# A change to a kernel

A Trainium2 kernel in raw Bass. Each change is traced through the code before it is run; then its result is given, and at the end why.

## The inputs

From the reference program:

~~~python
D_MODEL = 2048
BATCH = 1
SEQ = 256
DEPTH = 2
CHUNK = 64
D_MIX = D_MODEL
N_MIXERS = 4
GROUP_W = D_MIX // N_MIXERS
LRU_HEADS = 4
LRU_BLOCK = GROUP_W // LRU_HEADS
LRU_CONV = 4
LRU_C = 8.0
SCONV_W = 3
GLA_HEADS = 4
GLA_DK = GROUP_W // (2 * GLA_HEADS)
GLA_DV = GROUP_W // GLA_HEADS
GLA_RANK = 16
GLA_TAU = 16.0
ATT_HEADS = 4
ATT_HD = GROUP_W // ATT_HEADS
ATT_PREV_CHUNKS = 8
ATT_BAND = ATT_PREV_CHUNKS + 1
REL_CLIP = 256
N_GROUPS = 4
EXPERTS_PER_GROUP = 4
N_EXPERTS = N_GROUPS * EXPERTS_PER_GROUP
TOP_K = 2
D_EXPERT = D_MODEL // 4
LN_EPS = 1e-5
RMS_EPS = 1e-6
DN_ALPHA = (2 * DEPTH) ** 0.25
DN_BETA = (8 * DEPTH) ** -0.25
IN_SPLITS = (GROUP_W, GROUP_W,
             GROUP_W, GROUP_W, GROUP_W,
             GLA_HEADS * GLA_DK, GLA_HEADS * GLA_DK, GROUP_W, GROUP_W, GLA_RANK,
             GROUP_W, GROUP_W, GROUP_W)
D_IN = sum(IN_SPLITS)
SPLIT_POINTS = tuple(int(p) for p in np.cumsum(IN_SPLITS)[:-1])
~~~

The reference program's inputs, by name, type and shape:

~~~text
x: float32 [1, 256, 2048]
ln0_g: float32 [2048]
ln0_b: float32 [2048]
w_in: float32 [2, 2048, 5648]
conv_a_w: float32 [2, 4, 512]
conv_a_b: float32 [2, 512]
lru_wa: float32 [2, 4, 128, 128]
lru_ba: float32 [2, 512]
lru_wx: float32 [2, 4, 128, 128]
lru_bx: float32 [2, 512]
lru_lam: float32 [2, 512]
conv_b_w: float32 [2, 3, 512]
gla_wa2: float32 [2, 16, 256]
gla_ba2: float32 [2, 256]
gla_norm_w: float32 [2, 512]
att_rel_bias: float32 [2, 4, 513]
w_out: float32 [2, 2048, 2048]
ln1_g: float32 [2, 2048]
ln1_b: float32 [2, 2048]
w_rg: float32 [2, 2048, 4]
b_rg: float32 [2, 4]
w_re: float32 [2, 2048, 16]
b_re: float32 [2, 16]
w_gate: float32 [2, 16, 2048, 512]
w_up: float32 [2, 16, 2048, 512]
w_down: float32 [2, 16, 512, 2048]
ln2_g: float32 [2, 2048]
ln2_b: float32 [2, 2048]
~~~

## The kernel

This version passes the check below. Parts that the changes do not touch are left out, as marked.

~~~python
from contextlib import ExitStack
import numpy as np
import concourse.bass as bass
from concourse import mybir
F32 = mybir.dt.float32
I32 = mybir.dt.int32
U32 = mybir.dt.uint32
ALU = mybir.AluOpType
ACT = mybir.ActivationFunctionType
AX = mybir.AxisListType
P = 128
BLK = 64
# ... lines 13 to 19 left out
C_A = 4096
RANK = 16
ROWS = {"conv_a_w": (0, 16), "conv_a_b": (16, 4), "lru_ba": (20, 4), "lru_bx": (24, 4), "lru_lam": (28, 4),
        "conv_b_w": (32, 12), "gla_ba2": (44, 2), "gla_norm_w": (46, 4)}
NROWS = 50
class Signal:
    def __init__(self, sem, per_layer):
        self.sem, self.per_layer = sem, per_layer
    def at(self, layer, k):
        return layer * self.per_layer + k
def trunk(nc, x, ln0_g, ln0_b, w_in, conv_a_w, conv_a_b, lru_wa, lru_ba, lru_wx, lru_bx, lru_lam, conv_b_w,
          gla_wa2, gla_ba2, gla_norm_w, att_rel_bias, w_out, ln1_g, ln1_b, w_rg, b_rg, w_re, b_re,
          w_gate, w_up, w_down, ln2_g, ln2_b, out):
    _, T, D = x.shape
    L, E = w_gate.shape[0], w_gate.shape[1]
    F = w_gate.shape[3]
    KD = D // P
    KF = F // P
    NT = T // P
    CH = 64
    NC = T // CH
    HEADS = 4
    G = w_rg.shape[2]
    NR = G + E
# ... lines 44 to 52 left out
    LRU_C, TAU = 8.0, 16.0
    ctx = ExitStack()
    with ctx:
        def sb(name, shape, dt=F32):
            return ctx.enter_context(nc.sbuf_tensor(name, shape, dt))
        def semaphore(name):
            return ctx.enter_context(nc.semaphore(name))
        def signal(name, per_layer):
            return Signal(semaphore(name), per_layer)
# ... lines 62 to 64 left out
        def area(kib, words):
            return arena[:, kib * KB:kib * KB + words]
        def unit(kib):
            return area(kib, 1024)
        def blocks(ap, n):
            return ap.rearrange("p (b t) -> p b t", b=n)
        hT = area(0, KD * T).rearrange("p (k t) -> p k t", k=KD)
        mixT = area(16, KD * T).rearrange("p (k t) -> p k t", k=KD)
        a_qT, a_kT, a_v, a_H = unit(32), unit(36), unit(40), unit(44)
        a_P = blocks(area(48, HEADS * 384), HEADS)
        a_PT = blocks(area(54, HEADS * 384), HEADS)
# ... lines 76 to 84 stand in the diff
        c_sq, c_rs = unit(44), unit(48)
        r_x, r_g, r_u, r_r, r_i = unit(52), unit(56), unit(60), unit(40), unit(76)
# ... lines 87 to 93 stand in the diff
        hot = area(36, 2 * S).rearrange("p (t s) -> p t s", t=NT)
        hotw = area(40, 2 * S).rearrange("p (t s) -> p t s", t=NT)
        xe = area(72, KD * BLK).rearrange("p (k s) -> p k s", k=KD)
        hmid, sgate = area(76, 256), area(77, 256)
# ... lines 98 to 104 stand in the diff
        lo_row, hi_row = sb("lo_row", [1, P]), sb("hi_row", [1, P])
        par = sb("par", [P, L, NROWS])
        cs, csn = sb("cs", [P, L, 4]), sb("csn", [P, L, 4])
        cur, cur_cs = sb("cur", [P, NROWS]), sb("cur_cs", [P, 2, 4])
# ... lines 109 to 115 stand in the diff
        stats = sb("stats", [P, NT, 4, 6])
        mv = sb("mv", [P, NT, 2])
        rstd = sb("rstd", [P, NT, 2])
        nmax, rsum = sb("nmax", [P, 2, HEADS]), sb("rsum", [P, 2, HEADS])
        blast = sb("blast", [P, 8])
        def small(at, shape):
            n = int(np.prod(shape))
            ap = arena[:, 48 * KB + at:48 * KB + at + n]
            if len(shape) == 2:
                return ap.rearrange("p (a b) -> p a b", b=shape[1])
            return ap.rearrange("p (a b c) -> p a b c", b=shape[1], c=shape[2])
        lg = small(0, (NT, NR))
# ... lines 128 to 136 left out
        carry = sb("carry", [P, 1])
        tabi = sb("tabi", [P, 4, 16], I32)
        ps = ctx.enter_context(nc.psum_tensor("ps", [P, 8, 512], F32))
        def banks(b, n):
            return ps[:, b:b + n, :].rearrange("p b n -> p (b n)")
        def slab(slot):
            return ring[:, slot, :].rearrange("p (k n) -> p k n", k=KD)
        def slab_down(slot):
# ... lines 145 to 152 stand in the diff
        gb1_loaded, gb2_loaded = signal("gb1_loaded", 32), signal("gb2_loaded", 32)
        stored = semaphore("stored")
        consts = semaphore("consts")
        par_T, par_ready = semaphore("par_T"), semaphore("par_ready")
        sp_in, sp_exp, cs_ready = semaphore("sp_in"), semaphore("sp_exp"), semaphore("cs_ready")
        var_ready, std_ready, xn_ready = (semaphore(n) for n in ("var_ready", "std_ready", "xn_ready"))
        xnT_done, hT_act, hT_dve = (semaphore(n) for n in ("xnT_done", "hT_act", "hT_dve"))
        h_ready = semaphore("h_ready")
        acc_full = signal("acc_full", 2 * (N_IN + N_OUT))
        z_evac = signal("z_evac", 2 * (N_IN - 1))
        res_add = signal("res_add", 2 * N_OUT)
        att_scores, att_max, att_exp, att_prob = (signal(n, 1) for n in ("att_scores", "att_max", "att_exp", "att_prob"))
        att_pT, att_pTs, att_o, att_done = (signal(n, 1) for n in ("att_pT", "att_pTs", "att_o", "att_done"))
        ca_done, ca_evac, la_done, la_abs, la_ln, bc_ready = (
            signal(n, 1) for n in ("ca_done", "ca_evac", "la_done", "la_abs", "la_ln", "bc_ready"))
        exps_ready, qk_ready, bl_ready, dec_ready = (signal(n, 1) for n in ("exps_ready", "qk_ready", "bl_ready", "dec_ready"))
        ke_T, ke_evac, gsc_done, gsc_evac = (signal(n, 1) for n in ("ke_T", "ke_evac", "gsc_done", "gsc_evac"))
        kv_done, state_ready, go_done, sq_ready, ms_done, ms_sqrt, gla_done = (
            signal(n, 1) for n in ("kv_done", "state_ready", "go_done", "sq_ready", "ms_done", "ms_sqrt", "gla_done"))
        u_ready, gates_done, sig_ready, at_ready, om_ready, mult_ready, lru_done, gates_free = (
# ... lines 173 to 178 stand in the diff
        cur_ready = semaphore("cur_ready")
        gath_done = signal("gath_done", KD)
        gath_act, gath_dve = signal("gath_act", KD // 2), signal("gath_dve", KD // 2)
        xe_ready, gu_done, sg_ready, hm_ready, hmT_done, hmT_ready, y_done, yraw_ready, yt_done, y_evac = (
            semaphore(n) for n in ("xe_ready", "gu_done", "sg_ready", "hm_ready", "hmT_done", "hmT_ready", "y_done",
                                   "yraw_ready", "yt_done", "y_evac"))
        yS_done = signal("yS_done", 16)
        yS_act, yS_dve = signal("yS_act", 8), signal("yS_dve", 8)
        sc_done, ffn_add = signal("sc_done", 2 * N_OUT), signal("ffn_add", 2 * N_OUT)
        block = ctx.enter_context(nc.Block())
        def expert_row(eng, row, e):
            hi = {0: S, 1: T // BLK, 2: 4096}[row]
            return eng.value_load(tabi[0:1, row, bass.ds(e, 1)], min_val=1 if row == 1 else 0, max_val=hi)
        def bank_order(head):
            return (head % 2) * 2 + head // 2
        def block_start(first, j):
            return nc.s_assert_within(first + j * BLK, 0, S, skip_runtime_bounds_check_because=
                                      "a block starts at or before its expert's last slot")
        @block.sync
        def _(sp_eng):
            eng = sp_eng
            def load(l, slab_index, slot, halves):
# ... lines 201 to 207 stand in the diff
                    eng.wait_ge(half_used, l * (2 * (FIRST_E + 3 * E)) + max(2 * s + 2, 4))
                    for i in (1, 0):
                        eng.dma_start(slab(s % SLOTS)[:, 8 * i:8 * i + 8, :], src[:, 8 * i:8 * i + 8, :]
                                      ).then_inc(slab_loaded[s % SLOTS][i], 16)
                for c in range(N_OUT):
                    s = N_IN + c
                    src = w_out[bass.ds(l, 1), :, c * 512:c * 512 + 512].rearrange("o (k p) n -> p (o k) n", p=P)
                    load(l, s, s % SLOTS, [(slab(s % SLOTS)[:, 8 * i:8 * i + 8, :], lambda i=i: src[:, 8 * i:8 * i + 8, :])
                                           for i in range(2)])
                with eng.Fori(0, E) as e:
                    eng.wait_ge(half_used, l * (2 * (FIRST_E + 3 * E)) + 2 * (FIRST_E + 3 * e + 1) + 2)
                    for i in range(2):
                        for m, w in enumerate((w_gate, w_up)):
                            src = w.rearrange("l e d f -> (l e) d f")[bass.ds(l * E + e, 1)].rearrange(
                                "o (p k) n -> p (o k) n", k=KD)
                            eng.dma_start(slab(m)[:, 8 * i:8 * i + 8, :], src[:, 8 * i:8 * i + 8, :]
                                          ).then_inc(slab_loaded[m][i], 16)
                    src = w_down.rearrange("l e f d -> (l e) f d")[bass.ds(l * E + e, 1)].rearrange(
# ... lines 226 to 234 stand in the diff
                eng.memset(t[:], 0.0)
            eng.memset(causal[:], 1.0)
# ... lines 237 to 241 left out
            eng.affine_select(out=ident[:], in_=ident[:], compare_op=ALU.not_equal, fill=1.0, base=0,
                              pattern=[[-1, P]], channel_multiplier=1)
            eng.affine_select(out=anti[:], in_=anti[:], compare_op=ALU.not_equal, fill=1.0, base=-(P - 1),
                              pattern=[[1, P]], channel_multiplier=1)
            eng.affine_select(out=before[:], in_=before[:], compare_op=ALU.is_ge, fill=1.0, base=0,
                              pattern=[[-1, P]], channel_multiplier=1)
            eng.affine_select(out=causal[:], in_=causal[:], compare_op=ALU.is_ge, fill=0.0, base=0,
                              pattern=[[1, P]], channel_multiplier=-1)
            eng.iota(slot_iota[:], pattern=[[1, S]], base=0, channel_multiplier=0,
                     allow_small_or_imprecise_dtypes=True)
            eng.iota(desc[:], pattern=[[-1, 4]], base=4, channel_multiplier=0,
                     allow_small_or_imprecise_dtypes=True)
# ... lines 254 to 281 stand in the diff
            for c in range(0, 8, 2):
                eng.wait_ge(xnT_done, (2 * l + 1 + second) * 8 + c + 1)
                for k in (2 * c, 2 * c + 1):
                    last = eng.activation(hT[:, k, :], ps[:, c, (k % 2) * T:(k % 2) * T + T], ACT.Identity,
                                          bias=cur_ln[:, second, 1, k:k + 1],
                                          scale=cur_ln[:, second, 0, k:k + 1])
# ... lines 288 to 293 stand in the diff
                    eng.dma_start(par_rows[l * NROWS + r0:l * NROWS + r0 + n, :],
                                  ap[l].rearrange("k (b c) -> (k b) c", c=P)).then_inc(par_loaded, 16)
                for name, ap in (("conv_a_b", conv_a_b), ("lru_ba", lru_ba), ("lru_bx", lru_bx), ("lru_lam", lru_lam),
                                 ("gla_ba2", gla_ba2), ("gla_norm_w", gla_norm_w)):
# ... lines 298 to 334 stand in the diff
                def evacuate(s, func=ACT.Copy, scale=1.0):
                    d = dest[W_IN[s][0]]
                    for i in range(2):
                        eng.wait_ge(acc_full.sem, acc_full.at(l, 2 * s + i + 1))
                        eng.activation(d[:, i * 512:i * 512 + 512], ps[:, i, :], func, scale=scale
                                       ).then_inc(z_evac.sem, 1)
                evacuate(0, scale=float(P) ** -0.5)
# ... lines 342 to 345 left out
                for hd in range(HEADS):
                    eng.activation(a_P[:, hd, 0:P], ps[:, 2 + hd, 0:P], ACT.Exp, bias=nmax[:, 0, hd:hd + 1],
                                   accum_out=rsum[:, 0, hd:hd + 1])
                    last = eng.activation(a_P[:, hd, P:384], ps[:, 2 + hd, P:384], ACT.Exp, bias=nmax[:, 1, hd:hd + 1],
                                          accum_out=rsum[:, 1, hd:hd + 1])
                last.then_inc(att_exp.sem, 1)
                evacuate(4)
# ... lines 353 to 359 stand in the diff
                               ).then_inc(att_done.sem, 1)
                eng.wait_ge(la_abs.sem, la_abs.at(l, 1))
                eng.activation(c_t1, c_t1, ACT.Exp)
                eng.drain()
                eng.activation(c_t1, c_t1, ACT.Ln, bias=1.0).then_inc(la_ln.sem, 1)
                eng.wait_ge(bc_ready.sem, bc_ready.at(l, 1))
                eng.activation(c_qd, c_bcum, ACT.Exp, scale=1.0 / TAU)
                eng.activation(c_ki, c_bcum, ACT.Exp, scale=-1.0 / TAU)
                eng.activation(c_ke, c_t1, ACT.Exp, scale=1.0 / TAU)
                eng.activation(blast[:], c_bcum.rearrange("p (n c) -> p n c", c=CH)[:, :, CH - 1], ACT.Exp,
                               scale=1.0 / TAU).then_inc(exps_ready.sem, 1)
                evacuate(6)
                eng.wait_ge(ke_T.sem, ke_T.at(l, 1))
                eng.activation(c_keT.rearrange("p t c -> p (t c)"), ps[:, 3, :], ACT.Copy).then_inc(ke_evac.sem, 1)
# ... lines 374 to 382 left out
                eng.activation(c_rs, c_rs, ACT.Sqrt).then_inc(ms_sqrt.sem, 1)
# ... lines 384 to 394 left out
                for b in range(4):
                    eng.activation(r_t[:, b * T:b * T + T], r_r[:, b * T:b * T + T], ACT.Tanh,
                                   scale=cur_cs[:, 0, b:b + 1])
                eng.drain()
                for b in range(4):
                    last = eng.activation(r_r[:, b * T:b * T + T], r_r[:, b * T:b * T + T], ACT.Exp,
                                          scale=cur_cs[:, 1, b:b + 1])
                last.then_inc(at_ready.sem, 1)
                evacuate(9)
                eng.wait_ge(om_ready.sem, om_ready.at(l, 1))
                eng.activation(r_t, r_t, ACT.Sqrt).then_inc(mult_ready.sem, 1)
# ... lines 406 to 412 stand in the diff
                              ).then_inc(router_loaded.sem, 16)
# ... lines 414 to 419 stand in the diff
                    eng.wait_ge(gath_done.sem, gath_done.at(l, k + 1))
                    eng.activation(xgT[:, k, 0:S], ps[:, k % 8, :], ACT.Identity,
# ... lines 422 to 428 stand in the diff
                    with eng.Fori(0, n) as j:
                        eng.wait_ge(gu_done, g0 + j + 2)
                        eng.activation(sgate, ps[:, 0, 0:256], ACT.Silu).then_inc(sg_ready, 1)
                        eng.wait_ge(hmT_done, g0 + j + 1)
                        eng.activation(hmT.rearrange("p q n -> p (q n)"), ps[:, 1, 0:256], ACT.Copy
                                       ).then_inc(hmT_ready, 1)
# ... lines 435 to 440 stand in the diff
                            last = eng.activation(dst[:, c, :, :, bass.ds(block_start(first, j), BLK)], src[:, c], ACT.Copy)
                        last.then_inc(y_evac, 1)
                for c in range(0, 16, 2):
                    eng.wait_ge(yS_done.sem, yS_done.at(l, c + 1))
                    eng.activation(ySort[:, c // 4, (c % 4) * 512:(c % 4) * 512 + 512], ps[:, c % 8, :], ACT.Copy
# ... lines 446 to 452 stand in the diff
            def turn(n):
                eng.wait_ge(xn_ready, (n + 1) * NT)
                for c in range(8):
                    for k in (2 * c, 2 * c + 1):
                        for t in range(NT):
# ... lines 458 to 471 stand in the diff
                n_load = l * PER_SLOT + s // SLOTS + 1
                eng.wait_ge(slab_loaded[slot][0], 16 * n_load)
                eng.wait_ge(slab_loaded[slot][1], 16 * n_load)
                for i in range(2):
                    if s >= 1:
                        eng.wait_ge(z_evac.sem, z_evac.at(l, 2 * (s - 1) + i + 1))
                    if token_major:
                        for k in range(KD):
                            last = eng.matmul(ps[:, i, :], hT[:, k, i * P:i * P + P], w[:, k, :],
                                              start=(k == 0), stop=(k == KD - 1))
                    else:
                        for b in (2 * i, 2 * i + 1):
                            for k in range(KD):
                                last = eng.matmul(ps[:, i, (b % 2) * T:(b % 2) * T + T], w[:, k, b * P:b * P + P],
                                                  hT[:, k, :], start=(k == 0), stop=(k == KD - 1))
                    last.then_inc(acc_full.sem, 1)
# ... lines 488 to 501 stand in the diff
                        for sbk in range(t + 1):
                            o = ps[:, 2 + hd, (t + sbk) * P:(t + sbk) * P + P]
# ... lines 504 to 512 left out
                for hd in range(HEADS):
                    for c in range(3):
# ... lines 515 to 521 stand in the diff
                eng.wait_ge(att_pTs.sem, att_pTs.at(l, 1))
                eng.wait_ge(ca_evac.sem, ca_evac.at(l, 1))
                eng.wait_ge(z_evac.sem, z_evac.at(l, 6))
                v = blocks(a_v, NT)
                for hd in range(HEADS):
# ... lines 527 to 530 left out
                for b in range(2):
                    last = eng.matmul(ps[:, 2, b * T:b * T + T], c_wa2[:, b * P:b * P + P], c_aT, start=True, stop=True)
# ... lines 533 to 599 left out
                for c in range(N_OUT):
# ... lines 601 to 604 left out
                    for t in range(NT):
# ... lines 606 to 609 left out
                        for i, k in enumerate(order):
                            last = eng.matmul(ps[:, t, :], mixT[:, k, t * P:t * P + P], slab(s % SLOTS)[:, k, :],
                                              start=(i == 0), stop=(i == KD - 1))
                        last.then_inc(acc_full.sem, 1)
                    release()
                turn(2 * l + 1)
# ... lines 616 to 625 stand in the diff
                eng.matmul(ps[:, 1, 16:32], ones[:], M[:, 2, 0, :], start=True, stop=False)
                eng.matmul(ps[:, 1, 16:32], before[:], M[:, 2, 1, :], start=False, stop=True)
# ... lines 628 to 630 left out
                for k in range(KD):
                    if k >= 8:
                        if k % 2 == 0:
                            eng.wait_ge(gath_act.sem, gath_act.at(l, (k - 8) // 2 + 1))
                        else:
                            eng.wait_ge(gath_dve.sem, gath_dve.at(l, (k - 8) // 2 + 1))
                    for t in range(NT):
                        last = eng.matmul(ps[:, k % 8, :], h[:, t, k:D:KD], hot[:, t, :], start=(t == 0), stop=(t == NT - 1))
                    last.then_inc(gath_done.sem, 1)
                eng.wait_ge(gath_act.sem, gath_act.at(l, 8))
                eng.wait_ge(gath_dve.sem, gath_dve.at(l, 8))
# ... lines 642 to 646 left out
                def expert_block(g, e, last_block):
                    n_load = l * PER_SLOT + FIRST_E // SLOTS + e + 1
                    eng.wait_ge(xe_ready, g + 1)
                    for i in range(2):
# ... lines 651 to 657 left out
                        if i == 1:
                            last.then_inc(gu_done, 1)
# ... lines 660 to 678 left out
                    eng.wait_ge(y_evac, g + 1)
# ... lines 680 to 682 left out
                with eng.Fori(0, E) as e:
                    n, g0 = expert_row(eng, 1, e), expert_row(eng, 2, e)
# ... lines 685 to 688 left out
                n, g0 = expert_row(eng, 1, E - 1), expert_row(eng, 2, E - 1)
                eng.wait_ge(y_evac, g0 + n + 1)
# ... lines 691 to 709 left out
                turn(2 * l + 2)
        @block.vector
        def _(eng):
            def tt(o, a, b, op):
# ... lines 714 to 723 stand in the diff
                eng.drain()
                ts(rstd[:, :, 1], mv[:, :, 1], LN_EPS, None, ALU.add).then_inc(var_ready, 1)
                eng.wait_ge(std_ready, n + 1)
                eng.reciprocal(rstd[:, :, 1], rstd[:, :, 0])
# ... lines 728 to 743 stand in the diff
            ts(s0, lam, -1.0, 0.0, ALU.mult, ALU.max)
            eng.scalar_tensor_tensor(s1, lam, -1.0, lam, ALU.mult, ALU.min).then_inc(sp_in, 1)
            eng.wait_ge(sp_exp, 1)
            ts(s2, s1, 2.0, None, ALU.add)
# ... lines 748 to 750 left out
            tt(s1, s1, s2, ALU.mult)
            eng.drain()
            tt(s2, s1, s1, ALU.mult)
            eng.drain()
            ts(s3, s2, 1.0 / 17.0, 1.0 / 15.0, ALU.mult, ALU.add)
            for d in (13.0, 11.0, 9.0, 7.0, 5.0, 3.0, 1.0):
                eng.drain()
                tt(s3, s3, s2, ALU.mult)
                eng.drain()
                ts(s3, s3, 1.0 / d, None, ALU.add)
            eng.drain()
            tt(s3, s3, s1, ALU.mult)
            eng.drain()
            eng.scalar_tensor_tensor(s3, s3, 2.0, s0, ALU.mult, ALU.add)
# ... lines 765 to 774 stand in the diff
                eng.tensor_copy(cur_cs[:, 1, :], csn[:, bass.ds(l, 1), :].rearrange("p o r -> p (o r)"))
                eng.tensor_copy(cur_ln[:], lnc[:, bass.ds(2 * l + 1, 2), :, :]).then_inc(cur_ready, 1)
                eng.wait_ge(att_scores.sem, att_scores.at(l, 1))
                eng.tensor_reduce(nmax[:, 0, :], ps[:, 2:6, 0:P], AX.X, ALU.max, negate=True)
                eng.tensor_reduce(nmax[:, 1, :], ps[:, 2:6, P:384], AX.X, ALU.max, negate=True).then_inc(att_max.sem, 1)
# ... lines 780 to 782 left out
                for hd in range(HEADS):
# ... lines 784 to 794 left out
                for i in range(8):
                    sl = slice(i * CH, i * CH + CH)
# ... lines 797 to 804 left out
                tt(c_ke, c_ke, c_qk[:, 512:1024], ALU.mult).then_inc(qk_ready.sem, 1)
# ... lines 806 to 826 left out
                for n in range(3):
                    bank = (6, 7, 2)[n]
                    for b in range(2):
                        for i in range(2):
                            r = slice(64 * i, 64 * i + 64)
                            src = ps[r, bank, b * 256 + i * P:b * 256 + i * P + P]
# ... lines 833 to 863 left out
                for d in range(1, 3):
                    eng.drain()
                    for b in range(4):
                        eng.scalar_tensor_tensor(cv[:, b, d:T], pp[:, b, 0:T - d], column(l, "conv_b_w", (2 - d) * 4 + b),
                                                 cv[:, b, d:T], ALU.mult, ALU.add)
                eng.wait_ge(mult_ready.sem, mult_ready.at(l, 1))
                tt(r_i, r_i, r_t, ALU.mult)
                eng.drain()
# ... lines 872 to 877 stand in the diff
                    eng.wait_ge(acc_full.sem, acc_full.at(l, 21 + i))
                    tt(mixT[:, 4 + 2 * i:6 + 2 * i, :].rearrange("p k t -> p (k t)"), b_cv[:, i * 512:i * 512 + 512],
                       ps[:, i, :], ALU.mult).then_inc(mixb_ready.sem, 1)
                eng.wait_ge(h_ready, (2 * l + 1) * NT)
                for c in range(N_OUT):
                    for t in range(NT):
# ... lines 884 to 894 stand in the diff
                    eng.tensor_reduce(top, vals, AX.X, ALU.max)
                    eng.drain()
                    tt(rk, vals, top.to_broadcast([P, NT, 4]), ALU.is_equal)
                    eng.drain()
                    tt(rk, rk, desc[:].rearrange("p (o n) -> p o n", o=1).to_broadcast([P, NT, 4]), ALU.mult)
                    eng.drain()
                    eng.tensor_reduce(rkm, rk, AX.X, ALU.max)
                    eng.drain()
                    tt(dst, rk, rkm.to_broadcast([P, NT, 4]), ALU.is_equal)
# ... lines 904 to 916 left out
                tt(ex[:, :, 4:5], emax[:, 1], emax[:, 0], ALU.subtract).then_inc(ex_in.sem, 1)
# ... lines 918 to 921 left out
                tt(M[:, 2], M[:, 0], M[:, 1], ALU.add).then_inc(m_ready.sem, 1)
# ... lines 923 to 947 left out
                eng.tensor_copy(tabi[:, 0:3, :], tab).then_inc(tab_ready.sem, 1)
# ... lines 949 to 963 left out
                eng.memset(xgT[:, :, S:SP_], 0.0)
                ht = area(46, 512)
                for t in range(NT):
# ... lines 967 to 969 left out
                    tt(hotw[:, t, :], hotw[:, t, :], ht, ALU.add)
                    eng.drain()
                for k in range(1, KD, 2):
# ... lines 973 to 981 stand in the diff
                    eng.wait_ge(yS_done.sem, yS_done.at(l, c + 1))
                    eng.tensor_copy(ySort[:, c // 4, (c % 4) * 512:(c % 4) * 512 + 512], ps[:, c % 8, :]
                                    ).then_inc(yS_dve.sem, 1)
                eng.wait_ge(h_ready, (2 * l + 2) * NT)
                for c in range(N_OUT):
                    for t in range(NT):
# ... lines 988 to 995 stand in the diff
        'w_re', 'b_re', 'w_gate', 'w_up', 'w_down', 'ln2_g', 'ln2_b']
# ... lines 997 to 1011 left out
~~~

## The check

Each version is built for the chip and then run in the instruction-level simulator with its race detector on. The run must end, and the outputs must be finite and agree with the reference within bounds. A version can fail by a data race, a semaphore race, a deadlock, NaN or inf, wrong values, a read of memory that it has not written, or a refusal by the build. The simulator fills memory that was never written with NaN and refuses most reads of bytes that still belong to an earlier tile.

## Change 1, to the kernel above

~~~diff
--- before.py
+++ after.py
@@ -76,9 +76,8 @@
         c_qk, c_v, c_g = unit(60), unit(64), unit(68)
         c_bcum, c_t1 = area(72, 512), area(74, 512)
         c_qd, c_ki, c_ke = area(76, 512), area(78, 512), area(80, 512)
-        c_aT = area(82, T)[0:RANK, :]
-        c_wa2 = area(83, 256)[0:RANK, :]
-        c_wca = area(84, KD * RANK).rearrange("p (k r) -> p k r", k=KD)
+        c_aT, c_wa2 = area(82, T), area(83, 256)
+        c_wca = area(84, KD * 32).rearrange("p (k r) -> p k r", k=KD)
         c_keT = area(86, 512).rearrange("p (t c) -> p t c", t=NT)
         c_scT = blocks(unit(32), 8)
         c_state = area(36, 3 * 256).rearrange("p (n b v) -> p n b v", n=3, b=2)
@@ -87,7 +86,6 @@
         r_w = area(80, 1024).rearrange("p (m h j) -> p m h j", m=2, h=HEADS)
         r_t = unit(32)
         b_c, b_h, b_cv, b_p = unit(64), unit(68), unit(72), unit(36)
-        gb1 = area(72, 2 * D).rearrange("p (m n) -> p m n", m=2)
         xgT = area(0, KD * SP_).rearrange("p (k s) -> p k s", k=KD)
         yT = area(36, KD * SP_).rearrange("p (k s) -> p k s", k=KD)
         ySort = area(0, 4 * D).rearrange("p (b n) -> p b n", b=4)
@@ -98,7 +96,7 @@
         hmT = area(82, 2 * P).rearrange("p (q n) -> p q n", q=2)
         yraw = area(83, 1024)
         pw = area(78, 4 * T).rearrange("p (b t) -> p b t", b=4)
-        gb2 = area(56, 2 * D).rearrange("p (m n) -> p m n", m=2)
+        gb = area(56, 2 * D).rearrange("p (m n) -> p m n", m=2)
         par_rows = area(32, P)
         ident, ones, before, anti = sb("ident", [P, P]), sb("ones", [P, P]), sb("before", [P, P]), sb("anti", [P, P])
         causal = sb("causal", [P, P])
@@ -109,7 +107,9 @@
         cur_ln = sb("cur_ln", [P, 2, 2, KD])
         sp = sb("sp", [P, 4, L * 4])
         lnc = sb("lnc", [P, 1 + 2 * L, 2, KD])
-        wr = area(52, KD * NR).rearrange("p (k n) -> p k n", k=KD)
+        wr = area(52, KD * 32).rearrange("p (k n) -> p k n", k=KD)
+        lgp = area(44, T)
+        fold = sb("fold", [P, 32])
         br = area(54, NR)
         desc = sb("desc", [P, 4])
         slot_iota = sb("slot_iota", [P, S], mybir.dt.int16)
@@ -145,8 +145,10 @@
             return ring[:, slot, :].rearrange("p (k n) -> p k n", k=KF)
         slab_loaded = [[semaphore(f"slab_loaded_{s}{i}") for i in range(2)] for s in range(SLOTS)]
         half_used = semaphore("half_used")
-        x_loaded, par_loaded, lnc_loaded = semaphore("x_loaded"), semaphore("par_loaded"), semaphore("lnc_loaded")
-        small_loaded = signal("small_loaded", 16 * 3)
+        x_loaded = [semaphore(f"x_loaded_{t}") for t in range(NT)]
+        par_loaded, lnc_loaded, lnc0_loaded = semaphore("par_loaded"), semaphore("lnc_loaded"), semaphore("lnc0_loaded")
+        small_loaded = signal("small_loaded", 16 * 6)
+        pads_ready = semaphore("pads_ready")
         router_loaded = signal("router_loaded", 16 * 4)
         lru_loaded = signal("lru_loaded", 16 * 2)
         gb0_loaded = semaphore("gb0_loaded")
@@ -173,6 +175,8 @@
             signal(n, 1) for n in ("u_ready", "gates_done", "sig_ready", "at_ready", "om_ready", "mult_ready",
                                    "lru_done", "gates_free"))
         mixb_ready = signal("mixb_ready", 2)
+        lgp_done, lgp_ready = signal("lgp_done", 1), signal("lgp_ready", 1)
+        fold_ready = semaphore("fold_ready")
         logits_done, ex_in, ex_ready, m_ready, ranks_done, tab_ready, hot_ready = (
             signal(n, 1) for n in ("logits_done", "ex_in", "ex_ready", "m_ready", "ranks_done", "tab_ready", "hot_ready"))
         pwT_done, pw_ready = (signal(n, 1) for n in ("pwT_done", "pw_ready"))
@@ -201,7 +205,8 @@
                 eng.wait_ge(half_used, l * (2 * (FIRST_E + 3 * E)) + (2 * slab_index + 2))
                 for i, (dst, src) in enumerate(halves):
                     eng.dma_start(dst, src()).then_inc(slab_loaded[slot][i], 16)
-            eng.dma_start(h[:], x[0].rearrange("(t p) n -> p t n", p=P)).then_inc(x_loaded, 16)
+            for t in range(NT):
+                eng.dma_start(h[:, t, :], x[0, t * P:t * P + P, :]).then_inc(x_loaded[t], 16)
             with eng.Fori(0, L) as l:
                 for s, (_, c0) in enumerate(W_IN):
                     src = w_in[bass.ds(l, 1), :, c0:c0 + 512].rearrange("o (p k) n -> p (o k) n", k=KD)
@@ -226,9 +231,10 @@
                         "o (k p) n -> p (o k) n", p=P)
                     load(l, FIRST_E + 3 * e + 2, 2, [(slab_down(2)[:, 2 * i:2 * i + 2, :], lambda i=i: src[:, 2 * i:2 * i + 2, :])
                                                      for i in range(2)])
-            eng.wait_ge(h_ready, NT * (1 + 2 * L))
-            eng.dma_start(out[0].rearrange("(t p) n -> p t n", p=P), h[:]).then_inc(stored, 16)
-            eng.wait_ge(stored, 16)
+            for t in range(NT):
+                eng.wait_ge(h_ready, NT * 2 * L + t + 1)
+                eng.dma_start(out[0, t * P:t * P + P, :], h[:, t, :]).then_inc(stored, 16)
+            eng.wait_ge(stored, 16 * NT)
         @block.gpsimd
         def _(eng):
             for t in (ident, before, anti, lo_row, hi_row):
@@ -254,28 +260,14 @@
             eng.drain()
             eng.affine_select(out=causal[:, CH:P], in_=causal[:, CH:P], compare_op=ALU.is_ge, fill=0.0, base=-CH,
                               pattern=[[0, CH]], channel_multiplier=1).then_inc(consts, 1)
-            def affine_h(gb_loaded, gb_value, gb, read_done, read_value, before_last=()):
-                eng.wait_ge(gb_loaded, gb_value)
-                eng.wait_ge(read_done, read_value)
+            with eng.Fori(0, L) as l:
+                eng.wait_ge(gb1_loaded.sem, gb1_loaded.at(l, 32))
+                eng.wait_ge(gath_done.sem, gath_done.at(l, KD))
                 for t in range(NT):
                     eng.tensor_tensor(h[:, t, :], h[:, t, :], gb[:, 0, :], ALU.mult)
                 eng.drain()
-                for sem, value in before_last:
-                    eng.wait_ge(sem, value)
                 for t in range(NT):
                     eng.tensor_tensor(h[:, t, :], h[:, t, :], gb[:, 1, :], ALU.add).then_inc(h_ready, 1)
-            affine_h(gb0_loaded, 32, gb2, xnT_done, 8)
-            with eng.Fori(0, L) as l:
-                affine_h(gb1_loaded.sem, gb1_loaded.at(l, 32), gb1, gath_done.sem, gath_done.at(l, KD),
-                         ((gath_act.sem, gath_act.at(l, KD // 2)), (gath_dve.sem, gath_dve.at(l, KD // 2)),
-                          (tab_ready.sem, tab_ready.at(l, 1))))
-                eng.drain()
-                with eng.Fori(0, E) as e:
-                    first, n, g0 = expert_row(eng, 0, e), expert_row(eng, 1, e), expert_row(eng, 2, e)
-                    with eng.Fori(0, n) as j:
-                        eng.wait_ge(gu_done, g0 + j + 1)
-                        eng.tensor_copy(xe, xgT[:, :, bass.ds(block_start(first, j), BLK)]).then_inc(xe_ready, 1)
-                affine_h(gb2_loaded.sem, gb2_loaded.at(l, 32), gb2, xnT_done, (2 * l + 3) * 8)
         def norm_T_dyn(eng, l, second):
             eng.wait_ge(var_ready, 2 * l + 2 + second)
             eng.activation(rstd[:, :, 0], rstd[:, :, 1], ACT.Sqrt).then_inc(std_ready, 1)
@@ -288,6 +280,20 @@
                 last.then_inc(hT_act, 1)
         @block.scalar
         def _(eng):
+            for m, v in enumerate((ln0_g, ln0_b)):
+                eng.dma_start(lnc[:, 0, m, :], v.rearrange("(p k) -> p k", k=KD)).then_inc(lnc0_loaded, 16)
+            for m, v in enumerate((ln0_g, ln0_b)):
+                eng.dma_start(gb[:, m, :], v.rearrange("(o n) -> o n", o=1).to_broadcast([P, D])).then_inc(gb0_loaded, 16)
+            eng.drain().then_inc(y_evac, 1)
+            eng.wait_ge(var_ready, 1)
+            eng.activation(rstd[:, :, 0], rstd[:, :, 1], ACT.Sqrt).then_inc(std_ready, 1)
+            eng.wait_ge(lnc0_loaded, 32)
+            for c in range(0, 8, 2):
+                eng.wait_ge(xnT_done, c + 1)
+                for k in (2 * c, 2 * c + 1):
+                    last = eng.activation(hT[:, k, :], ps[:, c, (k % 2) * T:(k % 2) * T + T], ACT.Identity,
+                                          bias=lnc[:, 0, 1, k:k + 1], scale=lnc[:, 0, 0, k:k + 1])
+                last.then_inc(hT_act, 1)
             for l in range(L):
                 for name, ap in (("conv_a_w", conv_a_w), ("conv_b_w", conv_b_w)):
                     r0, n = ROWS[name]
@@ -298,37 +304,25 @@
                     r0, n = ROWS[name]
                     eng.dma_start(par_rows[l * NROWS + r0:l * NROWS + r0 + n, :],
                                   ap[l].rearrange("(b c) -> b c", c=P)).then_inc(par_loaded, 16)
-            vectors = [(ln0_g, ln0_b)]
+            vectors = []
             for l in range(L):
                 vectors += [(ln1_g[l], ln1_b[l]), (ln2_g[l], ln2_b[l])]
             for n, pair in enumerate(vectors):
                 for m, v in enumerate(pair):
-                    eng.dma_start(lnc[:, n, m, :], v.rearrange("(p k) -> p k", k=KD)).then_inc(lnc_loaded, 16)
-            for m, v in enumerate((ln0_g, ln0_b)):
-                eng.dma_start(gb2[:, m, :], v.rearrange("(o n) -> o n", o=1).to_broadcast([P, D])).then_inc(gb0_loaded, 16)
-            eng.drain().then_inc(y_evac, 1)
+                    eng.dma_start(lnc[:, n + 1, m, :], v.rearrange("(p k) -> p k", k=KD)).then_inc(lnc_loaded, 16)
             eng.wait_ge(sp_in, 1)
             eng.activation(sp[:, 1, :], sp[:, 1, :], ACT.Exp).then_inc(sp_exp, 1)
-            def norm_T(n, which, base):
-                eng.wait_ge(var_ready, base + 1)
-                eng.activation(rstd[:, :, 0], rstd[:, :, 1], ACT.Sqrt).then_inc(std_ready, 1)
-                for c in range(0, 8, 2):
-                    eng.wait_ge(xnT_done, base * 8 + c + 1)
-                    for k in (2 * c, 2 * c + 1):
-                        last = eng.activation(hT[:, k, :], ps[:, c, (k % 2) * T:(k % 2) * T + T], ACT.Identity,
-                                              bias=lnc[:, which, 1, k:k + 1], scale=lnc[:, which, 0, k:k + 1])
-                    last.then_inc(hT_act, 1)
-            eng.wait_ge(lnc_loaded, 16 * 2 * (1 + 2 * L))
-            norm_T(0, 0, 0)
             with eng.Fori(0, L) as l:
                 eng.wait_ge(h_ready, (2 * l + 1) * NT)
-                for m in range(1):
-                    rb = att_rel_bias[bass.ds(l, 1)]
-                    src = bass.AP(tensor=rb.tensor, offset=rb.offset + P + 1,
-                                  ap=[[1, P], [att_rel_bias.shape[2], HEADS], [1, T]])
-                    eng.dma_start(blocks(a_H, HEADS), src).then_inc(small_loaded.sem, 16)
-                eng.dma_start(c_wa2, gla_wa2[bass.ds(l, 1)].rearrange("o r c -> (o r) c")).then_inc(small_loaded.sem, 16)
-                eng.dma_start(c_wca, w_in[bass.ds(l, 1), :, C_A:C_A + RANK].rearrange("o (p k) n -> p (o k) n", k=KD)
+                rb = att_rel_bias[bass.ds(l, 1)]
+                src = bass.AP(tensor=rb.tensor, offset=rb.offset + P + 1,
+                              ap=[[1, P], [att_rel_bias.shape[2], HEADS], [1, T]])
+                eng.dma_start(blocks(a_H, HEADS), src).then_inc(small_loaded.sem, 16)
+                eng.wait_ge(pads_ready, l + 1)
+                for c in range(4):
+                    eng.dma_start(c_wa2[32 * c:32 * c + RANK, :], gla_wa2[bass.ds(l, 1)].rearrange("o r c -> (o r) c")
+                                  ).then_inc(small_loaded.sem, 16)
+                eng.dma_start(c_wca[:, :, 0:RANK], w_in[bass.ds(l, 1), :, C_A:C_A + RANK].rearrange("o (p k) n -> p (o k) n", k=KD)
                               ).then_inc(small_loaded.sem, 16)
                 dest = {"dq": a_qT, "dk": a_kT, "dv": a_v, "cqk": c_qk, "cv": c_v, "cg": c_g, "ax": r_x, "ag": r_g,
                         "bc": b_c, "bh": b_h}
@@ -353,7 +347,7 @@
                 eng.wait_ge(att_pT.sem, att_pT.at(l, 1))
                 eng.activation(a_PT, ps[:, 2:6, 0:384], ACT.Copy).then_inc(att_pTs.sem, 1)
                 eng.wait_ge(ca_done.sem, ca_done.at(l, 1))
-                eng.activation(c_aT, ps[0:RANK, 6, 0:T], ACT.Copy).then_inc(ca_evac.sem, 1)
+                eng.activation(c_aT, ps[:, 6, 0:T], ACT.Copy).then_inc(ca_evac.sem, 1)
                 evacuate(5, ACT.Silu)
                 eng.wait_ge(att_o.sem, att_o.at(l, 1))
                 eng.activation(mixT[:, 12:16, :].rearrange("p k t -> p (k t)"), banks(6, 2), ACT.Copy
@@ -406,7 +400,7 @@
                 eng.wait_ge(mixb_ready.sem, mixb_ready.at(l, 2))
                 eng.wait_ge(lru_done.sem, lru_done.at(l, 1))
                 for m, v in enumerate((ln1_g, ln1_b)):
-                    eng.dma_start(gb1[:, m, :], v[bass.ds(l, 1)].to_broadcast([P, D])).then_inc(gb1_loaded.sem, 16)
+                    eng.dma_start(gb[:, m, :], v[bass.ds(l, 1)].to_broadcast([P, D])).then_inc(gb1_loaded.sem, 16)
                 eng.dma_start(wr[:, :, 0:G], w_rg[bass.ds(l, 1)].rearrange("o (p k) g -> p (o k) g", k=KD)
                               ).then_inc(router_loaded.sem, 16)
                 eng.dma_start(wr[:, :, G:NR], w_re[bass.ds(l, 1)].rearrange("o (p k) g -> p (o k) g", k=KD)
@@ -414,6 +408,8 @@
                 eng.dma_start(br[:, 0:G], b_rg[bass.ds(l, 1)].to_broadcast([P, G])).then_inc(router_loaded.sem, 16)
                 eng.dma_start(br[:, G:NR], b_re[bass.ds(l, 1)].to_broadcast([P, E])).then_inc(router_loaded.sem, 16)
                 norm_T_dyn(eng, l, 0)
+                eng.wait_ge(lgp_done.sem, lgp_done.at(l, 1))
+                eng.activation(lgp, ps[:, 0, 0:T], ACT.Copy).then_inc(lgp_ready.sem, 1)
                 eng.wait_ge(ex_in.sem, ex_in.at(l, 1))
                 eng.activation(ex, ex, ACT.Exp).then_inc(ex_ready.sem, 1)
                 for k in range(0, KD, 2):
@@ -422,7 +418,6 @@
                                    bias=cur_ln[:, 0, 1, k:k + 1], scale=cur_ln[:, 0, 0, k:k + 1]
                                    ).then_inc(gath_act.sem, 1)
                 eng.wait_ge(pwT_done.sem, pwT_done.at(l, 1))
-                eng.wait_ge(h_ready, (2 * l + 2) * NT)
                 eng.activation(pw.rearrange("p b t -> p (b t)"), banks(6, 2), ACT.Copy).then_inc(pw_ready.sem, 1)
                 with eng.Fori(0, E) as e:
                     first, n, g0 = expert_row(eng, 0, e), expert_row(eng, 1, e), expert_row(eng, 2, e)
@@ -435,6 +430,7 @@
                         eng.wait_ge(y_done, g0 + j + 1)
                         eng.activation(yraw, banks(2, 2), ACT.Copy).then_inc(yraw_ready, 1)
                         eng.wait_ge(yt_done, g0 + j + 1)
+                        eng.wait_ge(h_ready, (2 * l + 2) * NT)
                         dst = yT.rearrange("p (i c q) s -> p c i q s", i=2, c=2)
                         src = banks(4, 2).rearrange("p (i q c s) -> p c i q s", i=2, q=4, c=2)
                         for c in range(2):
@@ -446,7 +442,7 @@
                                    ).then_inc(yS_act.sem, 1)
                 eng.wait_ge(yS_done.sem, yS_done.at(l, 16))
                 for m, v in enumerate((ln2_g, ln2_b)):
-                    eng.dma_start(gb2[:, m, :], v[bass.ds(l, 1)].to_broadcast([P, D])).then_inc(gb2_loaded.sem, 16)
+                    eng.dma_start(gb[:, m, :], v[bass.ds(l, 1)].to_broadcast([P, D])).then_inc(gb2_loaded.sem, 16)
                 norm_T_dyn(eng, l, 1)
         @block.tensor
         def _(eng):
@@ -458,14 +454,10 @@
                             o = (k % 2) * T + t * P
                             last = eng.transpose(ps[:, c, o:o + P], h[:, t, k:D:KD], ident[:])
                     last.then_inc(xnT_done, 1)
-            eng.wait_ge(consts, 1)
-            eng.wait_ge(par_loaded, 16 * 8 * L)
-            eng.transpose(ps[:, 0, 0:L * NROWS], par_rows[0:L * NROWS, :], ident[0:L * NROWS, 0:L * NROWS]
-                          ).then_inc(par_T, 1)
-            eng.wait_ge(par_ready, 1)
-            turn(0)
             eng.drain().then_inc(half_used, HALVES)
             eng.drain().then_inc(gu_done, 1)
+            eng.wait_ge(consts, 1)
+            turn(0)
             def project(l, s, token_major):
                 slot = s % SLOTS
                 w = slab(slot)
@@ -488,14 +480,20 @@
                 return last
             def release():
                 eng.drain().then_inc(half_used, 2)
+            eng.wait_ge(hT_act, 4)
+            eng.wait_ge(hT_dve, 4)
+            eng.wait_ge(par_loaded, 16 * 8 * L)
+            eng.transpose(ps[:, 2, 0:L * NROWS], par_rows[0:L * NROWS, :], ident[0:L * NROWS, 0:L * NROWS]
+                          ).then_inc(par_T, 1)
             with eng.Fori(0, L) as l:
                 eng.wait_ge(hT_act, (2 * l + 1) * 4)
                 eng.wait_ge(hT_dve, (2 * l + 1) * 4)
                 for s in range(4):
                     project(l, s, W_IN[s][0] == "dv")
                     release()
+                eng.wait_ge(small_loaded.sem, small_loaded.at(l, 96))
                 eng.wait_ge(z_evac.sem, z_evac.at(l, 4))
-                eng.wait_ge(small_loaded.sem, small_loaded.at(l, 48))
+                eng.wait_ge(par_ready, 1)
                 qT, kT, band = blocks(a_qT, 4), blocks(a_kT, 4), blocks(a_H, 4)
                 for hd in range(HEADS):
                     for t in range(NT):
@@ -515,7 +513,9 @@
                         last = eng.transpose(ps[:, 2 + hd, c * P:c * P + P], a_P[:, hd, c * P:c * P + P], ident[:])
                 last.then_inc(att_pT.sem, 1)
                 for k in range(KD):
-                    last = eng.matmul(ps[0:RANK, 6, 0:T], c_wca[:, k, :], hT[:, k, :], start=(k == 0), stop=(k == KD - 1))
+                    c = 32 * (k % 4)
+                    last = eng.matmul(ps[c:c + 32, 6, 0:T], c_wca[:, k, :], hT[:, k, :], start=(k < 4), stop=(k >= KD - 4),
+                                      tile_position=(0, c))
                 last.then_inc(ca_done.sem, 1)
                 project(l, 5, False)
                 release()
@@ -616,10 +616,16 @@
                 eng.wait_ge(router_loaded.sem, router_loaded.at(l, 64))
                 eng.wait_ge(hT_act, (2 * l + 2) * 4)
                 eng.wait_ge(hT_dve, (2 * l + 2) * 4)
+                for k in range(KD):
+                    c = 32 * (k % 4)
+                    last = eng.matmul(ps[c:c + 32, 0, 0:T], wr[:, k, :], hT[:, k, :], start=(k < 4), stop=(k >= KD - 4),
+                                      tile_position=(0, c))
+                last.then_inc(lgp_done.sem, 1)
+                eng.wait_ge(lgp_ready.sem, lgp_ready.at(l, 1))
+                eng.wait_ge(fold_ready, 1)
                 for t in range(NT):
-                    for k in range(KD):
-                        last = eng.matmul(ps[:, 0, t * NR:t * NR + NR], hT[:, k, t * P:t * P + P], wr[:, k, :],
-                                          start=(k == 0), stop=(k == KD - 1))
+                    last = eng.matmul(ps[:, 2, t * NR:t * NR + NR], lgp[:, t * P:t * P + P], fold[:, 0:NR],
+                                      start=True, stop=True)
                 last.then_inc(logits_done.sem, 1)
                 eng.wait_ge(m_ready.sem, m_ready.at(l, 1))
                 eng.matmul(ps[:, 1, 0:16], before[:], M[:, 2, 0, :], start=True, stop=True)
@@ -714,10 +720,7 @@
                 return eng.tensor_tensor(o, a, b, op)
             def ts(o, a, s1, s2, op0, op1=None):
                 return eng.tensor_scalar(o, a, s1, s2, op0, op1) if op1 is not None else eng.tensor_scalar(o, a, s1, None, op0)
-            def norm(n, gb):
-                for t in range(NT):
-                    for c in range(4):
-                        eng.bn_stats(stats[:, t, c, :], h[:, t, c * 512:c * 512 + 512])
+            def norm(n, gb, vectors_there=None):
                 eng.drain()
                 for t in range(NT):
                     eng.bn_aggr(mv[:, t, :], stats[:, t, :, :].rearrange("p c s -> p (c s)"))
@@ -728,16 +731,30 @@
                 eng.drain()
                 for t in range(NT):
                     ts(h[:, t, :], h[:, t, :], mv[:, t, 0:1], rstd[:, t, 1:2], ALU.subtract, ALU.mult).then_inc(xn_ready, 1)
+                if vectors_there:
+                    eng.wait_ge(*vectors_there)
                 for c in range(1, 8, 2):
                     eng.wait_ge(xnT_done, n * 8 + c + 1)
                     for k in (2 * c, 2 * c + 1):
                         g_, b_ = gb[:, 0, k:k + 1], gb[:, 1, k:k + 1]
                         last = ts(hT[:, k, :], ps[:, c, (k % 2) * T:(k % 2) * T + T], g_, b_, ALU.mult, ALU.add)
                     last.then_inc(hT_dve, 1)
+            def affine_h(gb_loaded, value):
+                eng.wait_ge(gb_loaded, value)
+                for t in range(NT):
+                    tt(h[:, t, :], h[:, t, :], gb[:, 0, :], ALU.mult)
+                    eng.drain()
+                    tt(h[:, t, :], h[:, t, :], gb[:, 1, :], ALU.add).then_inc(h_ready, 1)
             def column(l, name, i):
                 return cur[:, ROWS[name][0] + i:ROWS[name][0] + i + 1]
+            for t in range(NT):
+                eng.wait_ge(x_loaded[t], 16)
+                for c in range(4):
+                    eng.bn_stats(stats[:, t, c, :], h[:, t, c * 512:c * 512 + 512])
+            norm(0, lnc[:, 0], (lnc0_loaded, 32))
+            affine_h(gb0_loaded, 32)
             eng.wait_ge(par_T, 1)
-            eng.tensor_copy(par[:].rearrange("p l r -> p (l r)"), ps[:, 0, 0:L * NROWS]).then_inc(par_ready, 1)
+            eng.tensor_copy(par[:].rearrange("p l r -> p (l r)"), ps[:, 2, 0:L * NROWS]).then_inc(par_ready, 1)
             eng.drain()
             lam = par[:, :, ROWS["lru_lam"][0]:ROWS["lru_lam"][0] + 4]
             s0, s1, s2, s3 = (sp[:, i, :].rearrange("p (l b) -> p l b", l=L) for i in range(4))
@@ -765,10 +782,13 @@
             eng.drain()
             ts(cs[:], s3, LRU_C, None, ALU.mult)
             ts(csn[:], s3, -LRU_C, None, ALU.mult).then_inc(cs_ready, 1)
-            eng.wait_ge(x_loaded, 16)
-            eng.wait_ge(lnc_loaded, 16 * 2 * (1 + 2 * L))
-            norm(0, lnc[:, 0])
+            eng.wait_ge(consts, 1)
+            eng.tensor_reduce(fold[:], ident[:].rearrange("p (c n) -> p n c", c=4), AX.X, ALU.add).then_inc(fold_ready, 1)
+            eng.wait_ge(lnc_loaded, 16 * 4 * L)
+            eng.drain()
             with eng.Fori(0, L) as l:
+                eng.memset(c_wa2, 0.0)
+                eng.memset(c_wca[:, :, RANK:32], 0.0).then_inc(pads_ready, 1)
                 eng.wait_ge(hT_act, (2 * l + 1) * 4)
                 eng.tensor_copy(cur[:], par[:, bass.ds(l, 1), :].rearrange("p o r -> p (o r)"))
                 eng.tensor_copy(cur_cs[:, 0, :], cs[:, bass.ds(l, 1), :].rearrange("p o r -> p (o r)"))
@@ -872,6 +892,7 @@
                 for b in range(4):
                     sl = slice(b * T, b * T + T)
                     eng.tensor_tensor_scan(r_u[:, sl], r_r[:, sl], r_i[:, sl], 0.0, ALU.mult, ALU.add)
+                eng.memset(wr[:, :, NR:32], 0.0)
                 eng.drain()
                 tt(mixT[:, 0:4, :].rearrange("p k t -> p (k t)"), r_u, r_g, ALU.mult).then_inc(lru_done.sem, 1)
                 for i in range(2):
@@ -884,11 +905,12 @@
                         eng.wait_ge(acc_full.sem, acc_full.at(l, 2 * (N_IN + c) + t + 1))
                         sl = h[:, t, c * 512:c * 512 + 512]
                         eng.scalar_tensor_tensor(sl, sl, ALPHA, ps[:, t, :], ALU.mult, ALU.add).then_inc(res_add.sem, 1)
-                eng.drain()
+                        eng.drain()
+                        eng.bn_stats(stats[:, t, c, :], sl)
                 norm(2 * l + 1, cur_ln[:, 0])
                 eng.wait_ge(router_loaded.sem, router_loaded.at(l, 64))
                 eng.wait_ge(logits_done.sem, logits_done.at(l, 1))
-                tt(lg, ps[:, 0, 0:NT * NR].rearrange("p (t n) -> p t n", t=NT),
+                tt(lg, ps[:, 2, 0:NT * NR].rearrange("p (t n) -> p t n", t=NT),
                    br.rearrange("p (o n) -> p o n", o=1).to_broadcast([P, NT, NR]), ALU.add)
                 eng.drain()
                 def first_of(dst, vals, top):
@@ -973,9 +995,14 @@
                     eng.wait_ge(gath_done.sem, gath_done.at(l, k + 1))
                     ts(xgT[:, k, 0:S], ps[:, k % 8, :], cur_ln[:, 0, 0, k:k + 1],
                        cur_ln[:, 0, 1, k:k + 1], ALU.mult, ALU.add).then_inc(gath_dve.sem, 1)
+                eng.drain()
                 with eng.Fori(0, E) as e:
-                    n, g0 = expert_row(eng, 1, e), expert_row(eng, 2, e)
+                    first, n, g0 = expert_row(eng, 0, e), expert_row(eng, 1, e), expert_row(eng, 2, e)
                     with eng.Fori(0, n) as j:
+                        eng.wait_ge(gu_done, g0 + j + 1)
+                        eng.wait_ge(gath_act.sem, gath_act.at(l, KD // 2))
+                        eng.tensor_scalar(xe, xgT[:, :, bass.ds(block_start(first, j), BLK)], 1.0, None, ALU.mult
+                                          ).then_inc(xe_ready, 1)
                         eng.wait_ge(sg_ready, g0 + j + 1)
                         tt(hmid, sgate, ps[:, 0, 256:512], ALU.mult).then_inc(hm_ready, 1)
                 for c in range(1, 16, 2):
@@ -988,8 +1015,10 @@
                         eng.wait_ge(sc_done.sem, sc_done.at(l, 2 * c + t + 1))
                         sl = h[:, t, c * 512:c * 512 + 512]
                         eng.scalar_tensor_tensor(sl, sl, ALPHA, ps[:, 2 * c + t, :], ALU.mult, ALU.add)
-                eng.drain()
+                        eng.drain()
+                        eng.bn_stats(stats[:, t, c, :], sl)
                 norm(2 * l + 2, cur_ln[:, 1])
+                affine_h(gb2_loaded.sem, gb2_loaded.at(l, 32))
                 eng.drain()
 _INS = ['x', 'ln0_g', 'ln0_b', 'w_in', 'conv_a_w', 'conv_a_b', 'lru_wa', 'lru_ba', 'lru_wx', 'lru_bx', 'lru_lam',
         'conv_b_w', 'gla_wa2', 'gla_ba2', 'gla_norm_w', 'att_rel_bias', 'w_out', 'ln1_g', 'ln1_b', 'w_rg', 'b_rg',
~~~

### Trace

1. The hunks, in order.
- Layout: `c_aT`, `c_wa2` become 128 partitions, `c_wca` and `wr` grow to KD*32 words; `gb1` (72 to 88 KiB) is dropped, `gb2` becomes `gb` (56 to 72 KiB); new `lgp` (44 to 45 KiB) and `fold`.
- Semaphores: `x_loaded[t]`, `lnc0_loaded`, `pads_ready`, `lgp_done`, `lgp_ready`, `fold_ready`; `small_loaded` becomes 96 per layer.
- Sync: load and store are split per `t`.
- GpSimd: only the LN1 affine stays; the `gath_act`, `gath_dve`, `tab_ready` waits and the `xe` copy go.
- Scalar: LN0 comes first, parameter DMAs after it; four `c_wa2` DMAs behind `pads_ready`; LN1 and LN2 vectors go to `gb`; `lgp` copy; the `h_ready` wait moves into the expert loop.
- Tensor: `turn(0)` moves up; the parameter transpose goes to bank 2; column-tiled `ca` and router matmuls; a fold matmul into bank 2.
- Vector: `bn_stats` moves out of `norm`; new `affine_h`, `fold`, pad memsets and the `xe` copy.

2. Start-up counts. T=256, NT=2, KD=16, L=2, NR=20. The order is `x_loaded[t]`, `norm(0)`, `var_ready` 1, Sqrt, `xn_ready` 2, `turn(0)`, `xnT_done` 8, then `hT_act` 4 and `hT_dve` 4. `par_loaded` reaches 16*8*2=256. `lnc_loaded` has 4 pairs, 8 DMAs, 128 = `16 * 4 * L`. `half_used` and `gu_done` are seeded before `turn(0)`. No wait here depends on a later one.

3. Parameter transpose into bank 2. It follows `hT_act` 4 and `hT_dve` 4, so the LN0 reads of the bank are over. The scores into banks 2 to 5 now follow `eng.wait_ge(par_ready, 1)`. PSUM is covered.

4. `par_rows = area(32, P)` and `a_qT = unit(32)` share bytes 32 to 32.5 KiB. `evacuate(0)` writes `dest[W_IN[0][0]]` after `acc_full` 1, which TensorE raises in `project(0, 0)`. That lies behind the transpose in the queue, and the Trainium skill, PSUM — Partial Sum Buffer, states that matmuls start and complete in program order. The transpose waited for `par_loaded`, so the DMAs have landed as well.

5. `h_ready`. Vector `affine_h(gb0_loaded, 32)` gives 1 and 2; GpSimd gives 3 and 4 in layer 0; Vector gives 5 and 6; layer 1 gives 7, 8 and 9, 10. The store waits for `NT*2*L + t + 1` = 9 and 10, each raised after the add on `h[:, t]`. Can two engines' increments mix? GpSimd needs `gath_done`, far behind the Vector increments, and Vector waits `(2*l+2)*NT` before its own. The Vector affine rewrites `h` after `norm` has waited for `xnT_done` n*8+8 at c=7, so the transposes have finished.

6. `gb` against its neighbours, LN1. It covers `r_u` (60), `b_c` (64), `b_h` (68), `r_g` (56). The DMA follows `mixb_ready` 2 and `lru_done` 1; `lru_done` rides on the read of `r_u` and `r_g`, and `mixb_ready` comes later on Vector than the convolution. GpSimd then reads `gb` until `h_ready` 4. `yT` is KD*SP_ words from 36 KiB; with `xe` at 72 it can reach over `gb`. Its Scalar write now stands behind `eng.wait_ge(h_ready, (2 * l + 2) * NT)`, which orders it after those reads. `pw` (78 to 82), `xe`, `hmid`, `hmT` and `yraw` no longer meet `gb`.

7. `gb` for LN2. The DMA follows `yS_done` 16, when TensorE has read `yT`. Does it overtake GpSimd's LN1 reads? Scalar has already passed the `h_ready` wait, since n is at least 1. In the next layer the Scalar loop opens with `h_ready` at (2l+1)*NT, so `c_qk`, `c_v`, `c_g` are written after Vector's last read of `gb`.

8. Pads. `c_wa2` is 83 to 84 KiB and `c_wca` 512 words, 84 to 86, ending where `c_keT` starts. Vector sets both at the loop top, and `pads_ready` l+1 rides on the second memset only. The first memset, on `c_wa2`, has no increment of its own, and the DMAs overwrite it. The Trainium skill, PSUM — Partial Sum Buffer, calls the VectorE queue strict FIFO, and the cross-engine wait is on the later instruction's completion; the page does not state completion order for this engine, so a doubt remains. In layer 1 the memsets overwrite `yraw` (83 to 87) and follow `sc_done`, after its last read. `small_loaded` gets 1+4+1 = 6 DMAs, 96, and TensorE waits for all of it.

9. `r_w` (80 to 84 KiB) overlaps `c_wa2` in both versions. Its load (`lru_loaded`) is among the left-out lines.

10. The `ca` matmul. k=0..3 start quadrants 0 to 3, k=12..15 stop them. The same skill page says that groups in different quadrants of one bank are independent. `tile_position=(0, c)` matches the output partition c. Rows 16 to 31 of each quadrant are zero through the pad. The copy takes all 128 partitions, all written. `c_wa2` holds the 16 weight rows at 0, 32, 64, 96 with zeros between, so the K=128 matmul sums the four partials correctly.

11. Router pad. `wr` is 512 words, 52 to 54 KiB, ending where `br` starts, inside `r_x` (52 to 56). `eng.memset(wr[:, :, NR:32], 0.0)` stands after the scan, then a drain, then `lru_done`. The Vector reads of `r_x` precede `u_ready` or, for the later ones, `om_ready`; both feed `mult_ready`, which Vector waits on before the memset. The DMAs write columns 0:20 only and follow `lru_done`; TensorE waits `router_loaded` 64. All 32 columns are written before the read.

12. Router fold. Bank 0 is written after `hT_act` and `hT_dve`. `lgp` at 44 to 45 KiB lies over `c_sq`, finished before the output projection; `ht` starts at 46, `lg` at 48, and `hotw` fills 40 to 44 when S=512, the width the gather copy implies. `fold[p, n]` sums `ident[p, 32c+n]`, which is 1 where p mod 32 = n. The result [128 tokens, 20] is the sum of four partials, in bank 2, columns 0:20 and 20:40, and Vector reads bank 2 after `logits_done`. The gather reuses bank 0 after `lgp_ready` and bank 2 after `m_ready`, which follows the read.

13. The `xe` copy on Vector. Odd `xgT` rows and the pad are covered by the new drain, even rows by `gath_act` 8. With `gu_done` seeded at 1, block g waits g+1, so block g-1's matmuls have read `xe`. The chain `xe_ready` g+1, `gu_done` g+2, `sg_ready` g+1, `hm_ready` has no cycle. `tabi` was written by Vector before several drains. Scalar lost the `h_ready` wait that implied `tab_ready`; it reads `tabi` after `gath_done` and `pwT_done`, which depend on `hot`, built on Vector after the `tabi` copy.

14. Neighbours on the same engine. Each `bn_stats` follows a drain, and `norm` opens with a drain before `bn_aggr`. Its increments `res_add` precede the statistics, which read only `h`. In `affine_h` the multiply reads `h` written by the normalising `ts`, with eight `hT` instructions between and no printed drain; the increments on `xn_ready` came back through `xnT_done`, which orders the writes before the multiply. The layer-0 residual add waits `h_ready` 2.

15. Weighing. No certain fault was found: the counts agree, and every new read has a prior writer. The possible faults are, first, a reported race on the `c_wa2` memset against its DMAs, and then a refusal of the fp32 column-tiled matmul or of extra registers on Vector. The riskiest new access is the `yT` write over `gb`, closed by `eng.wait_ge(h_ready, (2 * l + 2) * NT)`. The version is expected to pass, with a data race as the likeliest alternative.

Verdict before the run: it passes the check (chance of passing: 57 in 100).

### Result

The version passed the check.

## Why change 1 passed

A near version failed with a data race:

~~~text
RaceCondition: Single-core race (core 0)
READ(cs) without proper synchronization with prior op WRITE(cs) which is DVE instruction #51, but this READ is only synchronized with DVE instructions through #50.
Prior Instruction I-2533 : DVE TensorScalarPtr out=[dt.float32@cs_set:[[8, 128], [1, 8]]] in=[dt.float32@sp_set+24:[[32, 128], [1, 8]], 8] op0=AluOpType.mult reverse0=False op1=AluOpType.bypass reverse1=False apply_transpose=False is_tensor_scalar_addr=False is_scalar_tensor_tensor=False is_tensor_tensor_scan=False negate_second_output=False 
Current Instruction I-2559 : DVE TensorCopy out=[dt.float32@cur_cs_set:[[8, 128], [1, 4]]] in=[dt.float32@cs_set:R[DVE_tmp_2564][[8, 128], [1, 4]]] 
~~~

From that version to this one:

~~~diff
--- before.py
+++ after.py
@@ -786,4 +786,5 @@
             eng.tensor_reduce(fold[:], ident[:].rearrange("p (c n) -> p n c", c=4), AX.X, ALU.add).then_inc(fold_ready, 1)
             eng.wait_ge(lnc_loaded, 16 * 4 * L)
+            eng.drain()
             with eng.Fori(0, L) as l:
                 eng.memset(c_wa2, 0.0)
~~~

The change moves `norm(0, ...)` ahead of the parameter set-up. In the earlier passing kernel, the drains inside `norm` stood between `ts(cs[:], s3, LRU_C, None, ALU.mult)` and the layer loop's copy of `cs` into `cur_cs[:, 0, :]`. The `eng.drain()` added after `eng.wait_ge(lnc_loaded, 16 * 4 * L)` replaces them.

The near version lacks that line. I-2533 writes 8 words of `cs` (L*4) from `sp` offset 24, which is `s3`. I-2559 reads 4 of them into `cur_cs`. The read is synchronized through #50, which matches the drain just before the write, and the write is #51. The waits on `consts`, `lnc_loaded` and `hT_act` 4 are met by increments that do not depend on `cs`.

The rule comes from the message: a VectorE read of a VectorE write needs a drain or semaphore behind that write, and queue order does not count. The drain also covers `csn`, which no message names.

The Trainium skill, VectorE: DVE Perf Modes, agrees that same-engine read-after-write is unsafe, but reports that one intervening DVE op removed the stale read. Five stand here: the `csn` write, the `fold` reduce, two memsets and the `cur` copy. Message and page disagree on this pair; the chip is not run.

The trace in hindsight. The outcome was reached without the place the near version exposes: no step follows `cs` or names the drain before the loop, and step 15 ranked the `yT` write riskiest. Steps 5 to 13 went through the counts and overlaps, leaving the memset of step 8 and the `r_w` overlap of step 9 open, and step 15 forecast from them.

Step 14 is false in "Each `bn_stats` follows a drain": the eight opening ones follow `eng.wait_ge(x_loaded[t], 16)`.

Steps 4, 6 to 9 and 11 to 13 rested partly on left-out lines (`W_IN`, `SP_`, readers of `yT`, `yraw` and `r_x`, `lru_loaded`, `S`, `hot`).

The run settles, for build and simulator, the `c_wa2` memset doubt of step 8 and the refusals feared in step 15.

To carry over. When a block that contains drains is moved out of a raw Bass VectorE stream, list at least every write before its old place that is read on VectorE after it, and find the drain or semaphore that now stands between each pair.
